# A change to a kernel

A Trainium2 kernel in Tile. Each change is traced through the code before it is run; then its result is given, and at the end why.

## The inputs

From the reference program:

~~~python
D_MODEL = 1024
BATCH = 1
SEQ = 512
DEPTH = 2
GRID_W = 64
CTX_LEN = 256
N_MIXERS = 2
N_HEADS = 16
N_KV_HEADS = 4
HEAD_DIM = 64
GROUP = N_HEADS // N_KV_HEADS
Q_WIDTH = N_HEADS * HEAD_DIM
KV_WIDTH = N_KV_HEADS * HEAD_DIM
WINDOW = 128
BLOCK = 128
SPAN = BLOCK + 2 * WINDOW
ROPE_BASE = 10000.0
AXIS_DIM = HEAD_DIM // 2
FOURIER_GROUPS = 4
FOURIER_GROUP_CH = D_MODEL // FOURIER_GROUPS
D_FF = 2816
N_MOD = 9
LN_EPS = 1e-5
ALPHA = (2.0 * DEPTH) ** 0.25
BETA = (8.0 * DEPTH) ** -0.25
NEG_INF = -1e30
N_ATTN_LAYERS = (DEPTH + N_MIXERS - 1) // N_MIXERS
N_FOURIER_LAYERS = (DEPTH + N_MIXERS - 2) // N_MIXERS
kernel_name = "hybrid_window_sink_gqa_fnet_macaron_deepnorm"
_drawn_inputs = setup_inputs
def setup_inputs(seed: int = 0) -> dict:
    key = jax.random.key(seed)
    ks = jax.random.split(key, 16)
    def nrm(k, shape, s):
        return jax.random.normal(k, shape, jnp.float32) * s
    qkv_w = Q_WIDTH + 2 * KV_WIDTH
    return {
        "x": nrm(ks[0], (BATCH, SEQ, D_MODEL), 1.0),
        "c": nrm(ks[1], (BATCH, D_MODEL), 1.0),
        "ctx": nrm(ks[2], (BATCH, CTX_LEN, D_MODEL), 1.0),
        "c_ctx": nrm(ks[3], (D_MODEL,), 1.0),
        "mod_w": nrm(ks[4], (DEPTH, D_MODEL, N_MOD * D_MODEL), D_MODEL ** -0.5),
        "mod_b": nrm(ks[5], (DEPTH, N_MOD * D_MODEL), 0.02),
        "ln_g": 1.0 + nrm(ks[6], (DEPTH, 3, D_MODEL), 0.02),
        "ln_b": nrm(ks[7], (DEPTH, 3, D_MODEL), 0.02),
        "ffn_wi": nrm(ks[8], (DEPTH, 2, D_MODEL, 2 * D_FF), D_MODEL ** -0.5),
        "ffn_wo": nrm(ks[9], (DEPTH, 2, D_FF, D_MODEL), BETA * D_FF ** -0.5),
        "attn_wqkv": nrm(ks[10], (N_ATTN_LAYERS, D_MODEL, qkv_w), D_MODEL ** -0.5),
        "attn_bqkv": nrm(ks[11], (N_ATTN_LAYERS, qkv_w), 0.02),
        "attn_wo": nrm(ks[12], (N_ATTN_LAYERS, Q_WIDTH, D_MODEL), BETA * Q_WIDTH ** -0.5),
        "attn_sink": nrm(ks[13], (N_ATTN_LAYERS, N_HEADS), 1.0),
        "fourier_wo": nrm(ks[14], (N_FOURIER_LAYERS, D_MODEL, D_MODEL), BETA * D_MODEL ** -0.5),
    }
def setup_inputs(seed=0):
    import zlib
    import numpy as np
    out = dict(_drawn_inputs(seed))
    spreads = {}
    factors = {'mod_b': 4.112, 'attn_bqkv': 8.0, 'attn_sink': 8.0}
    for name, (base, spread) in spreads.items():
        noise = np.random.default_rng([zlib.crc32(name.encode()), seed]).standard_normal(out[name].shape)
        drawn = base * np.exp(spread * noise) if base else spread * noise
        out[name] = __import__('jax').numpy.asarray(drawn.astype(out[name].dtype))
    for name, factor in factors.items():
        out[name] = (out[name] * factor).astype(out[name].dtype)
    return out
~~~

## The kernel

This version passes the check below. Parts that the changes do not touch are left out, as marked.

~~~python
import math
from contextlib import ExitStack
import numpy as np
import concourse.bass as bass
import concourse.tile as tile
from concourse import mybir
from concourse._compat import with_exitstack
F32 = mybir.dt.float32
F32R = mybir.dt.float32r
AF = mybir.ActivationFunctionType
ALU = mybir.AluOpType
P = 128
D = 1024
KC = D // P
SEQ = 512
NT = SEQ // P
CTX = 256
NCT = CTX // P
DFF = 2816
NF = DFF // P
NPAIR = NF
DEPTH = 2
HEADS = 16
KVH = 4
GRP = HEADS // KVH
HD = 64
FG = 4
FCH = D // FG
GRID_W = 64
ALPHA = float((2.0 * DEPTH) ** 0.25)
EPS = 1e-5
NEG = -1e30
RAW_AHEAD = 5
SPLIT_AHEAD = 3
TAIL = 4
HEAD = 6
HEAD_TURN = 2
HEAD_PE = 2
SLOTS = 37
PBUFS = 2
EVAC_DVE = (2,)
CORE_FETCH = 7
CORE_TILES = 5
class Pinned:
    def __init__(self, tc, engine):
        self.tc, self.engine, self.on = tc, engine, False
    def __getattr__(self, name):
        f = getattr(self.engine, name)
        def call(*args, **kw):
            ins = f(*args, **kw)
            if self.on:
                self.tc.keep_in_program_order(ins)
            return ins
        return call
class Engines:
    def __init__(self, tc):
        nc = tc.nc
        self.tensor, self.vector, self.scalar = (Pinned(tc, e) for e in (nc.tensor, nc.vector, nc.scalar))
        self.gpsimd, self.sync = nc.gpsimd, nc.sync
        self.tensor.on = True
    def pin(self, on):
        self.vector.on = self.scalar.on = on
class Emitter:
    def __init__(self, ctx, tc, ins, out):
        self.tc = tc
        self.nc = Engines(tc)
        self.ins = ins
        self.out = out
        self.pool = ctx.enter_context(tc.tile_pool(name="sb", bufs=1))
        self.psum = ctx.enter_context(
            tc.tile_pool(name="ps", bufs=4, space=bass.MemoryType.PSUM)
        )
        self.n = 0
    def name(self, s):
        self.n += 1
        return f"{s}_{self.n}"
    def const(self, shape, dtype, nm):
        return self.pool.tile(shape, dtype, tag=nm, name=nm, bufs=1)
    def slot(self, shape, dtype=F32, nm="s"):
        return self.pool.tile(shape, dtype, tag="slot", name=self.name(nm), bufs=SLOTS)
    def small(self, shape, nm="sm"):
        return self.pool.tile(shape, F32, tag="small", name=self.name(nm), bufs=24)
    def hbuf(self, shape, nm):
        return self.pool.tile(shape, F32R, tag="h", name=self.name(nm), bufs=2)
    def bank2(self, nm="ps"):
        return self.psum.tile([P, 1024], F32, tag="ps", name=self.name(nm), bufs=4)
    def mm(self, out, lhsT, rhs, start, stop):
        self.nc.tensor.matmul(out, lhsT, rhs, start=start, stop=stop)
    def turn(self, out, src):
        self.nc.tensor.transpose(out, src, self.ident)
    def split(self, hi, lo, src):
        self.nc.scalar.copy(hi, src)
        self.nc.vector.tensor_tensor(lo, src, hi.bitcast(F32), ALU.subtract)
    def mm3(self, out, s_hi, s_lo, m_hi, m_lo, start, stop):
        mm = self.mm
        mm(out, s_hi, m_hi, start=start, stop=False)
        mm(out, s_lo, m_hi, start=False, stop=False)
        mm(out, s_hi, m_lo, start=False, stop=stop)
    def plan(self, items):
        self.items = items
        self.raws = {}
        self.parts = {}
        self.n_raw = 0
        self.n_split = 0
        self.row_of = {}
    def load_raw(self, top):
        while self.n_raw < min(top, len(self.items)):
            r = self.slot([P, 1024], F32, "wr")
            self.nc.sync.dma_start(r, self.items[self.n_raw])
            self.raws[self.n_raw] = r
            self.n_raw += 1
    def gate_next(self):
        j = self.n_split
        self.load_raw(j + 1)
        row = self.row_of.pop(j, None)
        if row is not None:
            self.nc.vector.tensor_tensor(self.raws[j], self.raws[j], row, ALU.mult)
    def weights(self, i, ahead=SPLIT_AHEAD):
        top = len(self.items)
        while self.n_split < min(i + ahead + 1, top):
            self.load_raw(max(self.n_split + 1, i + max(RAW_AHEAD, ahead + 2) + 1))
            self.gate_next()
            j = self.n_split
            hi = self.slot([P, 1024], F32R, "wh")
            lo = self.slot([P, 1024], F32R, "wl")
            self.split(hi, lo, self.raws.pop(j))
            self.parts[j] = (hi, lo)
            self.n_split += 1
        return self.parts[i]
    def mod_plan(self, jobs):
        self.jobs = [(l, v, streams, k) for (l, v, streams) in jobs for k in range(KC)]
        self.mraw = {}
        self.n_mraw = 0
        self.n_job = 0
        self.acc = {}
        self.due = []
    def mod_reduce(self, l, v, s, a):
        nc = self.nc
        ps = self.bank2(nm="mp")
        for c in range(KC):
            self.turn(ps[:, c * P : (c + 1) * P], a[:, c * P : (c + 1) * P])
        col = self.col(l, s, v)
        t = self.small([P, KC], "mc")
        nc.vector.tensor_reduce(
            out=t, in_=ps.rearrange("p (c k) -> p c k", c=KC), axis=mybir.AxisListType.X, op=ALU.add
        )
        nc.vector.tensor_tensor(col, t, self.mod_b[l][:, v * KC : (v + 1) * KC], ALU.add)
    def mod_steps(self, n, ahead=2):
        nc = self.nc
        for _ in range(n):
            if self.n_job >= len(self.jobs):
                break
            while self.n_mraw < min(self.n_job + ahead + 1, len(self.jobs)):
                l, v, _, k = self.jobs[self.n_mraw]
                r = self.slot([P, 1024], F32, "mr")
# ... lines 156 to 163 left out
            for s in streams:
                sc = self.silu_c[:, s, k : k + 1]
                if k == 0:
                    a = self.slot([P, 1024], F32, "acc")
                    self.acc[s] = a
                    nc.vector.tensor_scalar(a, r, sc, None, ALU.mult)
                else:
                    a = self.acc[s]
                    nc.vector.scalar_tensor_tensor(a, r, sc, a, ALU.mult, ALU.add)
                if k == KC - 1:
                    self.due.append((self.n_job + 3, (l, v, s, self.acc.pop(s))))
    def mod_finish(self, upto):
        if upto > self.n_job:
            self.mod_steps(upto - self.n_job)
        while self.due:
            self.mod_reduce(*self.due.pop(0)[1])
    def col(self, l, s, v):
        return self.mod[l][s][:, v * KC : (v + 1) * KC]
    def affine_plain(self, l, s, j):
        G = self.small([P, KC], "G")
        self.nc.vector.tensor_scalar(G, self.col(l, s, 3 * j + 1), 1.0, None, ALU.add)
        return G, self.col(l, s, 3 * j)
    def affine_ln(self, l_ln, j_ln, l, s, j):
        nc = self.nc
        at = (l_ln * 3 + j_ln) * KC
        g = self.ln_g[:, at : at + KC]
        b = self.ln_b[:, at : at + KC]
        s1 = self.small([P, KC], "s1")
        G = self.small([P, KC], "G")
        B = self.small([P, KC], "B")
        nc.vector.tensor_scalar(s1, self.col(l, s, 3 * j + 1), 1.0, None, ALU.add)
        nc.vector.tensor_tensor(G, g, s1, ALU.mult)
        nc.vector.tensor_tensor(B, b, s1, ALU.mult)
        nc.vector.tensor_tensor(B, B, self.col(l, s, 3 * j), ALU.add)
        return G, B
    def gate_row(self, l, s, j, scale):
        nc = self.nc
        g = self.col(l, s, 3 * j + 2)
        ps = self.bank2(nm="gp")
        row = self.slot([P, 1024], F32, "gr")
        for c in range(KC):
            self.turn(
                ps[:, c * P : (c + 1) * P], g[:, c : c + 1].broadcast_to([P, P]))
        nc.scalar.activation(row, ps, AF.Copy, scale=scale)
        return row
    def fold(self, row, w0, n):
        for f in range(n):
            self.row_of[w0 + f] = row
    def ln_rows(self, l, j):
        rows = []
        for nm in ("ln_g_row", "ln_b_row"):
            r = self.slot([P, 1024], F32, nm)
            self.nc.sync.dma_start(r, self.ins[nm][l * 3 + j : l * 3 + j + 1].broadcast_to([P, D]))
            rows.append(r)
        return rows
    def norm_stage(self, st, t):
# ... lines 220 to 223 left out
        for h in range(2):
            sl = slice(h * 512, (h + 1) * 512)
            if "gate" in st:
                nc.vector.tensor_tensor(z[:, sl], y[:, sl], st["gate"][:, sl], ALU.mult)
                nc.vector.scalar_tensor_tensor(z[:, sl], x[:, sl], ALPHA, z[:, sl], ALU.mult, ALU.add)
            else:
                nc.vector.scalar_tensor_tensor(z[:, sl], x[:, sl], ALPHA, y[:, sl], ALU.mult, ALU.add)
            nc.vector.bn_stats(stats[:, h, :], z[:, sl])
        mv = self.small([P, 2], "mv")
        nc.vector.bn_aggr(mv, stats.rearrange("p a b -> p (a b)"))
        ve = self.small([P, 1], "ve")
        nc.vector.tensor_scalar(ve, mv[:, 1:2], EPS, None, ALU.add)
        rs = self.small([P, 1], "rs")
        nc.gpsimd.tensor_tensor(rs, ve, self.mhalf[:, 0:1], ALU.pow)
        if st["affine"] is None:
            st["n"][t] = (z, mv, rs)
            return
        nm = self.small([P, 1], "nm")
        nc.vector.scalar_tensor_tensor(nm, mv[:, 0:1], -1.0, rs, ALU.mult, ALU.mult)
        nc.scalar.activation(z, z, AF.Identity, bias=nm, scale=rs)
        st["n"][t] = z
    def flip_stage(self, st, t):
        nc = self.nc
        n = st["n"][t]
        G, B = st["affine"]
        ps = self.bank2(nm="tp")
        for c in range(KC):
            self.turn(ps[:, c * P : (c + 1) * P], n[:, c * P : (c + 1) * P])
        ht = self.slot([P, KC, P], F32, "ht")
        for c in range(KC):
            src = ps[:, c * P : (c + 1) * P]
            if c < KC // 2:
                nc.scalar.activation(ht[:, c], src, AF.Identity, bias=B[:, c : c + 1], scale=G[:, c : c + 1])
            else:
                nc.vector.tensor_scalar(ht[:, c], src, G[:, c : c + 1], B[:, c : c + 1], ALU.mult, ALU.add)
        for (hi, lo, k0, k1) in st["h"]:
            sl = slice(t * P, (t + 1) * P)
            self.split(hi[:, :, sl], lo[:, :, sl], ht[:, k0:k1])
    def keep_stage(self, st, t):
        nc = self.nc
        g, b = st["rows"]
        n, x = st["n"].pop(t), st["x"][t]
        nc.pin(True)
        nc.vector.tensor_tensor(x, n, g, ALU.mult)
        nc.vector.tensor_tensor(x, x, b, ALU.add)
        nc.pin(False)
    def out_stage(self, st, t):
        nc = self.nc
        g, b = st["rows"]
        (z, mv, rs), x = st["n"].pop(t), st["x"][t]
        for h in range(2):
            sl = slice(h * 512, (h + 1) * 512)
            nc.vector.scalar_tensor_tensor(z[:, sl], z[:, sl], mv[:, 0:1], g[:, sl], ALU.subtract, ALU.mult)
            nc.vector.scalar_tensor_tensor(x[:, sl], z[:, sl], rs, b[:, sl], ALU.mult, ALU.add)
            nc.sync.dma_start(self.out[t * P : (t + 1) * P, sl], x[:, sl])
    def ffn_up(self, pairs, h, N, quota, us, first=None, halves=False, late=None, held=None):
        nc = self.nc
        per = 1024 // N
        held = held or {}
        def ops(k):
            for hi, lo, k0, k1 in h:
                if k0 <= k < k1:
                    return hi[:, k - k0], lo[:, k - k0]
        def products(p, ps, sl):
            for half in range(2):
                if pairs[p][half] is None:
                    continue
                w_hi, w_lo = self.weights(pairs[p][half])
                o = ps[:, half * 512 + sl.start : half * 512 + sl.stop]
                for k in range(KC):
                    ws = slice(k * P, (k + 1) * P)
                    hh, hl = ops(k)
                    self.mm3(o, w_hi[:, ws], w_lo[:, ws], hh[:, sl], hl[:, sl], k == 0, k == KC - 1)
        def gated(p, ps):
            if p % per == 0:
                us.append(self.slot([P, per, N], F32, "u"))
            u = us[-1][:, p % per]
            sg = self.slot([P, N], F32, "sg")
            nc.scalar.activation(sg, ps[:, :N], AF.Silu)
            nc.vector.tensor_tensor(u, ps[:, 512 : 512 + N], sg, ALU.mult)
        p_late = NPAIR - 2
        p_first = 2
        start = self.n_job
        for p in range(NPAIR):
            if p == 0 and halves:
                for q in range(p_first):
                    held[q] = self.bank2(nm="up")
                    products(q, held[q], slice(0, N // 2))
                    if q == 0:
                        first[0]()
                for q in range(p_first):
                    products(q, held[q], slice(N // 2, N))
            elif p == 1 and first is not None and not halves:
                first[0]()
            if p == p_first + 1 and first is not None:
                first[1]()
            if p == p_late:
                late()
            if p in held:
                ps = held.pop(p)
                if not halves or p >= p_first:
                    products(p, ps, slice(0, N))
            else:
                ps = self.bank2(nm="up")
                products(p, ps, slice(0, N))
            gated(p, ps)
            if quota and p < p_late:
                goal = start + -(-quota * (p + 1) // p_late)
                self.mod_steps(goal - self.n_job)
    def project(self, w0, nf, stat, st, ntok, mid=None, keep=True):
        mm = self.mm
        st["y"] = {}
        st["n"] = {}
        ss = {}
        def one(f, t, halfs=(0, 1)):
            w_hi, w_lo = self.parts[w0 + f]
            s_hi, s_lo = ss[f]
            if t not in st["y"]:
                st["y"][t] = self.bank2(nm="y")
            y = st["y"][t]
            sl = slice(t * P, (t + 1) * P)
            for i, (s, w) in enumerate(((s_hi, w_hi), (s_hi, w_lo), (s_lo, w_hi))):
                for half in halfs:
                    cs = slice(half * 512, (half + 1) * 512)
                    mm(y[:, cs], s[:, sl], w[:, cs], start=(f == 0 and i == 0), stop=(f == nf - 1 and i == 2))
        body = nf - TAIL
        for f in range(body):
            self.weights(w0 + f, ahead=max(SPLIT_AHEAD, min(TAIL + 4, SPLIT_AHEAD + f - (body - 6))))
            ss[f] = stat(f)
            if f == body // 2 and mid is not None:
                mid()
            for t in range(ntok):
                one(f, t)
            self.parts.pop(w0 + f)
        for f in range(body, nf):
            self.weights(w0 + f, ahead=nf + 3 - f)
            ss[f] = stat(f)
        flips = []
        for t in range(ntok):
            for half in range(2):
                for f in range(body, nf):
                    one(f, t, (half,))
            self.norm_stage(st, t)
            if st["affine"] is None:
                self.out_stage(st, t)
                continue
            flips.append(t)
            if t > 0:
                self.flip_stage(st, flips.pop(0))
        for f in range(body, nf):
            self.parts.pop(w0 + f)
        def flip():
            self.flip_stage(st, flips.pop(0))
        def keeps():
            if keep:
                for t in range(ntok):
                    self.keep_stage(st, t)
        return flip, keeps
    def halves_of(self, us, N, count=NF):
        per = 1024 // N
        cache = {}
        def stat(f):
            i = f // per
            if i not in cache:
                n = min(per, count - i * per)
                hi = self.slot([P, per, N], F32R, "uh")
                lo = self.slot([P, per, N], F32R, "ul")
                self.split(hi[:, :n], lo[:, :n], us[i][:, :n])
                cache[i] = (hi, lo)
            hi, lo = cache[i]
            return hi[:, f % per], lo[:, f % per]
        return stat
    def new_h(self, nm):
        hi = self.hbuf([P, KC, SEQ], nm + "h")
        lo = self.hbuf([P, KC, SEQ], nm + "l")
        return [(hi, lo, 0, KC)]
    def half_step(self, ups, down, h, x, N, l, s, j, nxt, quota, first=None, halves=False, held=None, mid=None, out_h=None, keep=True, fold=True):
        us = []
        stat = self.halves_of(us, N)
        st = {}
        def late():
            self.mod_finish(self.n_job)
            gate = self.gate_row(l, s, j, 0.5)
            if fold:
                self.fold(gate, down, NF)
            else:
                st["gate"] = gate
            stat(0)
        self.ffn_up(ups, h, N, quota, us, first=first, halves=halves, late=late, held=held)
        st["x"] = x() if callable(x) else x
        def middle():
            if mid is not None:
                mid()
            if keep:
                st["rows"] = self.ln_rows(l, j)
        st["affine"] = None if nxt is None else self.affine_ln(l, j, nxt[0], s, nxt[1])
        if nxt is not None:
            st["h"] = out_h() if out_h is not None else self.new_h("h")
        rest = self.project(down, NF, stat, st, N // P, mid=middle, keep=keep)
        return rest, st
    def head(self):
        nc = self.nc
        ins = self.ins
        sync = nc.sync
        h = self.new_h("h0")
        hi, lo = h[0][0], h[0][1]
        banks = [self.bank2(nm="up") for _ in range(3)]
        scratch = self.bank2(nm="ms")
        G = self.const([P, KC], F32, "G0")
        raws, xts, ws = {}, {}, {}
        def load(k):
            raws[k] = []
            for i in range(2):
                r = self.slot([P, 4, 256], F32, "m0")
                sync.dma_start(r, ins["mod_head"][k, i])
                raws[k].append(r)
            if k % 2 == 0:
                xts[k // 2] = self.slot([P, 2, SEQ], F32, "xt")
                sync.dma_start(xts[k // 2], ins["xT"][k // 2])
            ws[k] = self.slot([P, HEAD * P], F32, "wr")
            sync.dma_start(ws[k], ins["wi_head"][k])
        accs = {}
        n_dve = KC - HEAD_PE
        def gather(k, part):
# ... lines 448 to 451 left out
            for i in range(cut if part else 0, n_dve if part else cut):
                r = raws[k][i // 4][:, i % 4]
                sc = self.silu_c[:, 0, i : i + 1]
                a = acc[:, i % 2]
                if i < 2:
                    nc.vector.tensor_scalar(a, r, sc, None, ALU.mult)
                else:
                    nc.vector.scalar_tensor_tensor(a, r, sc, a, ALU.mult, ALU.add)
            if part == 1:
                nc.vector.tensor_tensor(acc[:, 0], acc[:, 0], acc[:, 1], ALU.add)
        def reduce(k):
            at = (k % 2) * 512
            acc = accs.pop(k)
            for j in range(2):
                o = scratch[:, at + j * 256 + P : at + j * 256 + P + 1]
                for i in range(n_dve, KC):
                    self.mm(o, raws[k][i // 4][:, i % 4, j * P : (j + 1) * P], self.silu_c[:, 0, i : i + 1], i == n_dve, i == KC - 1)
            for j in range(2):
                self.turn(scratch[:, at + j * 256 : at + j * 256 + P], acc[:, 0, j * P : (j + 1) * P])
        def columns(k):
            at = (k % 2) * 512
            t = self.small([P, 2], "mc")
            nc.vector.tensor_reduce(
                out=t, in_=scratch[:, at : at + 512].rearrange("p (c k) -> p c k", c=2)[:, :, : P + (HEAD_PE > 0)],
                axis=mybir.AxisListType.X, op=ALU.add,
            )
            cols = slice(k, k + KC + 1, KC)
            nc.vector.tensor_tensor(mod[:, cols], t, self.mod_b[0][:, cols], ALU.add)
            nc.vector.tensor_scalar(G[:, k : k + 1], mod[:, KC + k : KC + k + 1], 1.0, None, ALU.add)
        parts = {}
        def w_split(k):
            wh = self.slot([P, HEAD * P], F32R, "wh")
            wl = self.slot([P, HEAD * P], F32R, "wl")
            nc.scalar.copy(wh, ws[k])
            (nc.vector.tensor_tensor(wl, ws[k], wh.bitcast(F32), ALU.subtract))
            parts[k] = (wh, wl)
        def h_split(k):
            src = xts[k // 2][:, k % 2]
            nc.scalar.activation(src, src, AF.Identity, bias=mod[:, k : k + 1], scale=G[:, k : k + 1])
            nc.scalar.copy(hi[:, k], src)
            (nc.vector.tensor_tensor(lo[:, k], src, hi[:, k].bitcast(F32), ALU.subtract))
        def products(k, m0, m1):
            wh, wl = parts[k]
            for m in range(m0, m1):
                cs = slice(m * P, (m + 1) * P)
                o = banks[m // 2][:, (m % 2) * 512 : (m % 2 + 1) * 512]
                self.mm3(o, wh[:, cs], wl[:, cs], hi[:, k], lo[:, k], k == 0, k == KC - 1)
# ... lines 499 to 529 left out
    def constants(self):
        nc, ins, sync = self.nc, self.ins, self.nc.sync
        self.ident = self.const([P, P], F32, "ident")
        sync.dma_start(self.ident, ins["ident"])
        self.mhalf = self.const([P, 1], F32, "mhalf")
        nc.vector.memset(self.mhalf, -0.5)
        self.mod_b, self.mod = [], []
        for l in range(DEPTH):
            b = self.const([P, 9 * KC], F32, f"mod_b{l}")
            sync.dma_start(b, ins["mod_b"][l])
            self.mod_b.append(b)
            self.mod.append([self.const([P, 9 * KC], F32, f"mod{l}_{s}") for s in range(2 if l == 0 else 1)])
    def run(self):
# ... lines 543 to 551 left out
        def add(*aps):
            at = len(items)
            items.extend(aps)
            return at
        def ffn_items(i, head=0):
            ups = []
            for p in range(NPAIR):
                pair = []
                for s in range(2):
                    pair.append(None if 2 * p + s < head else add(wi[i, p, s]))
                ups.append(tuple(pair))
            return ups, add(*[wo[i, f] for f in range(NF)])
# ... lines 564 to 569 left out
        w_l2 = ffn_items(2)
        w_t1 = add(ins["dft1"])
        w_t2 = add(*[ins["dft2"][i] for i in range(4)])
        w_fo = add(*[ins["fourier_wo"][k] for k in range(KC)])
# ... lines 574 to 580 left out
        h, held = self.head()
# ... lines 582 to 586 left out
        def load_x():
            for t in range(NT):
                r = self.slot([P, D], F32, "x")
                sync.dma_start(r, ins["x"][t])
                x.append(r)
            return x
        ch = []
        def ctx_input():
            cxt = []
            for i in range(2):
                r = self.slot([P, 4, CTX], F32, "cxt")
                sync.dma_start(r, ins["ctxT"][i])
                cxt.append(r)
            G, B = self.affine_plain(0, 1, 0)
            for i in range(2):
                hi = self.slot([P, 4, CTX], F32R, "chh")
                lo = self.slot([P, 4, CTX], F32R, "chl")
                for k in range(4):
                    kk = 4 * i + k
                    src = cxt[i][:, k]
                    nc.vector.tensor_scalar(src, src, G[:, kk : kk + 1], B[:, kk : kk + 1], ALU.mult, ALU.add)
                self.split(hi, lo, cxt[i])
                ch.append((hi, lo, 4 * i, 4 * i + 4))
        rest, st = self.half_step(
            w_l0[0], w_l0[1], h, load_x, SEQ, 0, 0, 0, (0, 1), 5 * KC, held=held, mid=ctx_input
        )
        h1 = st["h"]
        def load_cx():
            cx = []
            for t in range(NCT):
                r = self.slot([P, D], F32, "cx")
                sync.dma_start(r, ins["ctx"][t])
                cx.append(r)
            return cx
        def ctx_h():
            return [
                (self.slot([P, 4, CTX], F32R, "c2h"), self.slot([P, 4, CTX], F32R, "c2l"), 4 * i, 4 * i + 4)
                for i in range(2)
            ]
        rest, st = self.half_step(
            w_c0[0], w_c0[1], ch, load_cx, CTX, 0, 1, 0, (0, 1), 3 * KC, first=rest, out_h=ctx_h, keep=False, fold=False
        )
        self.fold(self.gate_row(0, 0, 1, 1.0), w_ao, KC)
        oT = self.attention(w_kv, w_q, w_ao, h1, st["h"], rest)
        st = dict(x=x)
        st["affine"] = self.affine_ln(0, 1, 0, 0, 2)
        st["h"] = self.new_h("h")
        def rows_01():
            st["rows"] = self.ln_rows(0, 1)
        rest = self.project(w_ao, KC, self.halves_of(oT, SEQ, KC), st, NT, mid=rows_01)
        rest, st = self.half_step(
            w_l1[0], w_l1[1], st["h"], x, SEQ, 0, 0, 2, (1, 0), 5 * KC, first=rest, halves=True
        )
        rest, st = self.half_step(
            w_l2[0], w_l2[1], st["h"], x, SEQ, 1, 0, 0, (1, 1), 5 * KC, first=rest, halves=True
        )
        self.fold(self.gate_row(1, 0, 1, 1.0), w_fo, KC)
        fT = self.fourier(w_t1, w_t2, w_fo, st["h"], rest)
        st = dict(x=x)
        st["affine"] = self.affine_ln(1, 1, 1, 0, 2)
        st["h"] = self.new_h("h")
        keeps = rest[1]
        def rows_11():
            keeps()
            st["rows"] = self.ln_rows(1, 1)
        rest = self.project(w_fo, KC, self.halves_of(fT, SEQ, KC), st, NT, mid=rows_11)
        rest, st = self.half_step(
            w_l3[0], w_l3[1], st["h"], x, SEQ, 1, 0, 2, None, 0, first=rest, halves=True
        )
    def rope(self, src, tab_c, tab_s, nh):
        nc = self.nc
        ab = self.slot([P, 2, nh * HD], F32, "ra")
        a, b = ab[:, 0], ab[:, 1]
        s3 = src.rearrange("p (h d) -> p h d", d=HD)
        nc.vector.tensor_tensor(
            a.rearrange("p (h d) -> p h d", d=HD), s3,
            tab_c.unsqueeze(1).broadcast_to([P, nh, HD]), ALU.mult,
        )
        s5 = src.rearrange("p (h a t d) -> p h a t d", h=nh, a=2, t=2)
        b5 = b.rearrange("p (h a t d) -> p h a t d", h=nh, a=2, t=2)
        t4 = tab_s.rearrange("p (a t d) -> p a t d", a=2, t=2)
        for i in range(2):
            nc.vector.tensor_tensor(
                b5[:, :, :, i], s5[:, :, :, 1 - i],
                t4[:, :, i].unsqueeze(1).broadcast_to([P, nh, 2, HD // 4]), ALU.mult,
            )
        nc.vector.tensor_tensor(a, a, b, ALU.add)
        return a
    def attention(self, w_kv, w_q, w_ao, h1, ch, rest):
# ... lines 676 to 678 left out
        mm = self.mm
        tabs = self.slot([P, 4, NT, HD], F32, "rope")
        sync.dma_start(tabs, ins["rope"])
        bkv = self.slot([P, 512], F32, "bkv")
        sync.dma_start(bkv, ins["b_qkv"][:, D:].broadcast_to([P, 512]))
        def h_ops(t, k):
            for hi, lo, k0, k1 in (h1 if t < NT else ch):
                if k0 <= k < k1:
                    c = (t if t < NT else t - NT) * P
                    return hi[:, k - k0, c : c + P], lo[:, k - k0, c : c + P]
        KX = [self.slot([P, 2, SEQ], F32R, f"K{g}") for g in range(KVH)]
        KC_ = [self.slot([P, 2, 2, CTX], F32R, f"KC{g}") for g in range(KVH // 2)]
        V = []
        def kv_post(tp, ps):
            V.append(self.slot([P, 2, KVH, 2 * HD], F32, "V"))
            kv = self.slot([P, 2, 512], F32, "kvb")
            for tt in range(2):
                nc.vector.tensor_tensor(kv[:, tt], ps[:, tt * 512 : (tt + 1) * 512], bkv, ALU.add)
            kks = []
            for tt in range(2):
                t = 2 * tp + tt
                kr = kv[:, tt, :256]
                if t < NT:
                    kr = self.rope(kr, tabs[:, 0, t], tabs[:, 1, t], KVH)
                kk2 = self.slot([P, 2, KVH, 2, HD], F32, "kk2")
                k4 = kr.rearrange("p (h d) -> p h d", d=HD)
                for r in range(2):
                    nc.scalar.copy(kk2[:, 0, :, r].bitcast(F32R), k4)
                for r in range(2):
                    nc.vector.tensor_tensor(kk2[:, 1, :, r], k4, kk2[:, 0, :, r], ALU.subtract)
                kks.append(kk2)
            for tt in range(2):
                v4 = kv[:, tt, 256:512].rearrange("p (h d) -> p h d", d=HD).unsqueeze(2)
                nc.scalar.copy(
                    V[tp][:, tt].rearrange("p h (r d) -> p h r d", r=2), v4.broadcast_to([P, KVH, 2, HD])
                )
            return tp, kks
        def kv_flip(tp, kks, tt):
            t = 2 * tp + tt
            flip = self.bank2(nm="kt")
            for g in range(KVH):
                for part in range(2):
                    self.turn(
                        flip[:, (g * 2 + part) * P : (g * 2 + part + 1) * P],
                        kks[tt][:, part, g].rearrange("p r d -> p (r d)"),
                    )
            for g in range(KVH):
                src = flip[:, g * 256 : (g + 1) * 256].rearrange("p (r q) -> p r q", r=2)
                if t < NT:
                    dst = KX[g][:, :, t * P : (t + 1) * P]
                else:
                    dst = KC_[g // 2][:, g % 2, :, (t - NT) * P : (t - NT + 1) * P]
                nc.scalar.copy(dst, src)
        Q = {}
        def q_bias(tp, i, ps):
            qb = self.slot([P, 2, 512], F32, "qb")
            for tt in range(2):
                nc.vector.tensor_tensor(
                    qb[:, tt], ps[:, tt * 512 : (tt + 1) * 512], bq[:, i * 512 : (i + 1) * 512], ALU.add
                )
            return tp, i, qb, {}
        def q_rope(tp, i, qb, q2s, tt):
            t = 2 * tp + tt
            qr = self.rope(qb[:, tt], tabs[:, 2, t], tabs[:, 3, t], 8)
            q2 = self.slot([P, 8, 2, HD], F32, "q2")
            src = qr.rearrange("p (h d) -> p h d", d=HD)
            nc.scalar.copy(q2[:, :, 0].bitcast(F32R), src)
            nc.vector.tensor_tensor(q2[:, :, 1], src, q2[:, :, 0], ALU.subtract)
            q2s[tt] = q2
        def q_post(tp, i, ps):
            q = q_bias(tp, i, ps)
            for tt in range(2):
                q_rope(*q, tt)
            return q
        def q_flip(tp, i, qb, q2s, tt):
            flip = self.bank2(nm="qt")
            for j in range(8):
                self.turn(flip[:, j * P : (j + 1) * P], q2s[tt][:, j].rearrange("p r d -> p (r d)"))
            q = self.slot([P, 8, P], F32R, "Q")
            nc.scalar.copy(q, flip.rearrange("p (j q) -> p j q", q=P))
            Q[2 * tp + tt, i] = q
        bq = None
        def group(tp, w0, last=False, between=None):
            ps = self.bank2(nm="qkv")
            for tt in range(2):
                for kp in range(KC // 2):
                    w_hi, w_lo = self.weights(w0 + kp, ahead=3 - kp + (kp if last and tt else 0))
                    for kk in range(2):
                        k = 2 * kp + kk
                        ws = slice(kk * 512, (kk + 1) * 512)
                        s_hi, s_lo = h_ops(2 * tp + tt, k)
                        self.mm3(
                            ps[:, tt * 512 : (tt + 1) * 512], s_hi, s_lo, w_hi[:, ws], w_lo[:, ws],
                            k == 0, k == KC - 1,
                        )
                if tt == 0 and between is not None:
                    between()
            if last:
                self.weights(w0 + 3, ahead=4)
            return ps
        flip, keeps = rest
        nc.pin(True)
        ps = group(0, w_kv)
        flip()
        k0 = kv_post(0, ps)
        ps = group(1, w_kv, between=lambda: kv_flip(*k0, 0))
        kv_flip(*k0, 1)
        k1 = kv_post(1, ps)
        ps = group(2, w_kv, last=True, between=lambda: kv_flip(*k1, 0))
        kv_flip(*k1, 1)
        bq = self.slot([P, D], F32, "bq")
        sync.dma_start(bq, ins["b_qkv"][:, :D].broadcast_to([P, D]))
        k2 = kv_post(2, ps)
        ps = group(0, w_q[0], between=lambda: kv_flip(*k2, 0))
        kv_flip(*k2, 1)
        q00 = q_post(0, 0, ps)
        ps = group(1, w_q[0], last=True, between=lambda: q_flip(*q00, 0))
        q_flip(*q00, 1)
        q10 = q_post(1, 0, ps)
        mask = self.slot([P, 896], F32, "mask")
        sync.dma_start(mask, ins["mask"])
        sink = self.const([P, HEADS], F32, "sink")
        sync.dma_start(sink, ins["sink"].broadcast_to([P, HEADS]))
        oT = []
        def scores(g, b):
            lo_t, hi_t = max(b - 1, 0), min(b + 1, NT - 1)
            nw = (hi_t - lo_t + 1) * P
            win = [KX[g][:, part, lo_t * P : lo_t * P + nw] for part in range(2)]
            cx = [KC_[g // 2][:, g % 2, part] for part in range(2)]
            w_t = list(range(lo_t, hi_t + 1))
            c_t = list(range(NT, NT + NCT))
            segs = [(cx, CTX), (win, nw)] if b == NT - 1 else [(win, nw), (cx, CTX)]
            keys = c_t + w_t if b == NT - 1 else w_t + c_t
            total = nw + CTX
            m0 = {0: 384, NT - 1: 0}.get(b, 256)
            c0 = 512 - segs[0][1]
            mx, nm, sm, es = (self.small([P, GRP], x) for x in ("mx", "nm", "sum", "es"))
            pr = self.pool.tile([P, GRP, 640], F32, tag="p", name=self.name("p"), bufs=PBUFS)
            s_l = [pr[:, j, :total] for j in range(GRP)]
            def expo(j):
                hd = g * GRP + j
                nc.vector.tensor_scalar(nm[:, j : j + 1], mx[:, j : j + 1], -1.0, None, ALU.mult)
                nc.scalar.activation(s_l[j], s_l[j], AF.Exp, bias=nm[:, j : j + 1], accum_out=sm[:, j : j + 1])
                if j % 2 == 1:
                    pair = slice(j - 1, j + 1)
                    nc.vector.tensor_tensor(es[:, pair], sink[:, hd - 1 : hd + 1], nm[:, pair], ALU.add)
                    nc.scalar.activation(es[:, pair], es[:, pair], AF.Exp)
            for j in range(GRP):
                hd = g * GRP + j
                q = Q[b, hd // 8][:, hd % 8]
                ps = self.bank2(nm="s")
                off = c0
                for (kp, n) in segs:
                    o = ps[:, off : off + n]
                    mm(o, q, kp[0], start=True, stop=False)
                    mm(o, q, kp[1], start=False, stop=True)
                    off += n
                nc.vector.tensor_tensor_reduce(
# ... lines 837 to 868 left out
        def values(g, b, keys, pT, o):
            nk = len(keys)
            if o is None:
                o = self.bank2(nm="o")[:, :512]
            for i, kt in enumerate(keys):
                mm(o, V[kt // 2][:, kt % 2, g], pT[i], start=(i == 0), stop=(i == nk - 1))
            tok = slice(b * P, (b + 1) * P)
            for r in range(2):
                rs = slice(r * HD, (r + 1) * HD)
                src = o[rs].rearrange("p (c r q) -> p c r q", c=2, r=2)[:, :, r]
                nc.scalar.copy(oT[g][rs, :, tok], src)
# ... lines 880 to 886 left out
        for n, (g, b) in enumerate(steps):
# ... lines 888 to 891 left out
            if b == 0 and g > 0:
                oT.append(self.slot([P, 2, SEQ], F32, "oT"))
            if n + 2 < len(steps):
                due.append(scores(*steps[n + 2]))
            if 0 < n < 5:
                q_flip(*(q01 if n < 3 else q11), (n - 1) % 2)
            if fetch:
                self.weights(self.n_split, ahead=0)
            values(*t)
            if n == 0:
                q11 = q_bias(1, 1, ps1)
            if n < 4:
                q_rope(*(q01 if n < 2 else q11), n % 2)
        nc.pin(False)
        return oT
    def fourier(self, w_t1, w_t2, w_fo, h, rest):
        nc = self.nc
        hi, lo = h[0][0], h[0][1]
        half = FCH // 2
        nq = half * 2 + 2
        t1h, t1l = self.weights(w_t1)
        ab = {}
        nyq = self.slot([P, NT, P], F32, "nyq")
        nc.vector.memset(nyq, 0.0)
        ab = {}
        nc.pin(True)
        for t in range(NT):
            pss = []
            for gp in range(FG // 2):
                ps = self.bank2(nm="ab")
                pss.append(ps)
                for gg in range(2):
                    for kk in range(2):
                        k = 4 * gp + 2 * gg + kk
                        ts = slice(t * P, (t + 1) * P)
                        cs = slice(kk * 512, kk * 512 + nq)
                        self.mm3(
                            ps[:, gg * 512 : gg * 512 + nq], hi[:, k, ts], lo[:, k, ts],
                            t1h[:, cs], t1l[:, cs], kk == 0, kk == 1,
                        )
            if t == 1:
                rest[0]()
            for gp in range(FG // 2):
                if t % 2 == 0:
                    ab[gp, t // 2] = (
                        self.slot([P, 2, 2, 2 * half], F32R, "ah"), self.slot([P, 2, 2, 2 * half], F32R, "al"),
                    )
                ah, al = ab[gp, t // 2]
                p3 = pss[gp].rearrange("p (g c) -> p g c", g=2)
                at = 64 * gp
                nc.scalar.copy(nyq[:, t, at : at + 33 : 32], p3[:, :, 2 * half])
                self.split(ah[:, t % 2], al[:, t % 2], p3[:, :, : 2 * half])
        ny = (self.slot([P, NT, P], F32R, "nyh"), self.slot([P, NT, P], F32R, "nyl"))
        self.split(ny[0], ny[1], nyq)
        t2 = [self.weights(w_t2 + i, ahead=3 - i) for i in range(4)]
        zero = self.slot([1, 256], F32, "zero")
        nc.vector.memset(zero, 0.0)
        nh = SEQ // 2
        n2 = nh + 2
        def along(o, part, ops):
            for t in range(NT):
                th, tl = t2[2 * part + t // 2]
                cs = slice((t % 2) * 512, (t % 2) * 512 + n2)
                s_hi, s_lo = ops(t)
                self.mm3(o, s_hi, s_lo, th[:, cs], tl[:, cs], t == 0, t == NT - 1)
        XX = self.pool.tile([P, FG, 2, SEQ], F32, tag="h", name=self.name("X"), bufs=2)
        banks = []
        for gr in range(FG):
            ps = self.bank2(nm="f")
            banks.append(ps)
            for part in range(2):
                cs = slice(part * half, (part + 1) * half)
                def ops(t):
                    ah, al = ab[gr // 2, t // 2]
                    return ah[:, t % 2, gr % 2, cs], al[:, t % 2, gr % 2, cs]
                along(ps[:, part * 512 : part * 512 + n2], part, ops)
            qs = self.slot([P, nh], F32, "qs")
            nc.scalar.copy(qs, ps[:, 512 : 512 + nh])
            X = XX[:, gr]
            for i, (near, far) in enumerate(((ALU.subtract, ALU.add), (ALU.add, ALU.subtract))):
                nc.vector.tensor_tensor(X[:, i, :nh], ps[:, :nh], qs, near)
                nc.vector.tensor_tensor(X[:, i, nh + 1 :], ps[:, nh - 1 : 0 : -1], qs[:, nh - 1 : 0 : -1], far)
            nc.scalar.copy(X[:, :, nh : nh + 1], ps[:, nh : nh + 1].unsqueeze(1).broadcast_to([P, 2, 1]))
            self.weights(w_fo + gr, ahead=0)
        pn = self.bank2(nm="pn")
        along(pn[:, :n2], 0, lambda t: (ny[0][:, t], ny[1][:, t]))
        for gr in range(FG):
            row = pn[32 * gr : 32 * gr + 1]
            nc.scalar.copy(XX[0:1, gr, 1, : nh + 1], row[:, : nh + 1])
            nc.vector.tensor_tensor(XX[0:1, gr, 1, nh + 1 :], row[:, nh - 1 : 0 : -1], zero[:, : nh - 1], ALU.add)
        nc.pin(False)
        return [XX[:, gr] for gr in range(FG)]
@with_exitstack
def kernel_body(ctx: ExitStack, tc: tile.TileContext, ins, out):
    Emitter(ctx, tc, ins, out).run()
def _constants():
    i = np.arange(P)
    a = np.zeros((P, P), np.float32)
    nxt = np.where(i[None, :] <= i[:, None], 0.0, NEG).astype(np.float32)
    prv = np.where(i[None, :] >= i[:, None], 0.0, NEG).astype(np.float32)
    z2 = np.zeros((P, 256), np.float32)
    mask = np.concatenate([z2, prv, a, nxt, z2], axis=1)
    axis = HD // 2
    tok = np.arange(SEQ)
    inv = (np.float32(10000.0) ** (-np.arange(0, axis, 2, dtype=np.float32) / np.float32(axis))).astype(np.float32)
    row = (tok // GRID_W).astype(np.float32)
    col = (tok % GRID_W).astype(np.float32)
    tc, tsn = [], []
    for pos in (row, col):
        ang = (pos[:, None] * inv).astype(np.float32).astype(np.float64)
        c, s = np.cos(ang), np.sin(ang)
        tc += [c, c]
        tsn += [-s, s]
# ... lines 1005 to 1007 left out
    rope = np.stack([tc, tsn, tc * sc, tsn * sc])
    rope = rope.reshape(4, NT, P, HD).transpose(2, 0, 1, 3)
    def dft(n):
        j = np.arange(n)
        ang = 2.0 * np.pi * ((j[:, None] * j[None, :]) % n) / n
        return np.cos(ang) / math.sqrt(n), np.sin(ang) / math.sqrt(n)
    half = FCH // 2
    c1, s1 = dft(FCH)
    t1 = np.zeros((FCH, 512))
    t1[:, :half] = c1[:, :half]
    t1[:, half : 2 * half] = s1[:, :half]
    t1[:, 2 * half] = c1[:, half]
    t1 = t1.reshape(2, P, 512).transpose(1, 0, 2)
    nh = SEQ // 2
    t2 = np.zeros((2, SEQ, 512))
    for i, tab in enumerate(dft(SEQ)):
        t2[i, :, : nh + 1] = tab[:, : nh + 1]
    t2 = t2.reshape(2, 2, 2, P, 512).transpose(0, 1, 3, 2, 4)
    return {
# ... lines 1027 to 1034 left out
    def cols(a):
        n = a.shape[0]
        return a.reshape(n, -1, P).transpose(0, 2, 1)
# ... lines 1038 to 1057 left out
    first = m["wi"][0].reshape(2 * NF, P, KC, P)[:HEAD]
# ... lines 1059 to 1070 left out
def kernel(**inputs):
# ... lines 1072 to 1075 left out
    for name, a in _layout(inputs).items():
        arrays[f"in_{name}_dram"] = a
        aps[name] = nc.dram_tensor(f"in_{name}_dram", a.shape, mybir.dt.from_np(a.dtype), kind="ExternalInput").ap()
    out = nc.dram_tensor("out_0_dram", (SEQ, D), F32, kind="ExternalOutput").ap()
# ... lines 1080 to 1084 left out
~~~

## The check

Each version is built for the chip and then run in the instruction-level simulator with its race detector on. The run must end, and the outputs must be finite and agree with the reference within bounds. A version can fail by a data race, a semaphore race, a deadlock, NaN or inf, wrong values, a read of memory that it has not written, or a refusal by the build. The simulator fills memory that was never written with NaN and refuses most reads of bytes that still belong to an earlier tile. Tile gives a tile its slot at its first write; tiles of one tag take their slots in the order in which the code first writes them, while other ready work may be reordered; a deadlock over slots is found when the kernel is built.

## Change 1, to the kernel above

~~~diff
--- before.py
+++ after.py
@@ -30,7 +30,6 @@
 ALPHA = float((2.0 * DEPTH) ** 0.25)
 EPS = 1e-5
 NEG = -1e30
-RAW_AHEAD = 5
 SPLIT_AHEAD = 3
 TAIL = 4
 HEAD = 6
@@ -38,7 +37,7 @@
 HEAD_PE = 2
 SLOTS = 37
 PBUFS = 2
-EVAC_DVE = (2,)
+EVAC_DVE = ()
 CORE_FETCH = 7
 CORE_TILES = 5
 class Pinned:
@@ -114,11 +113,11 @@
         self.load_raw(j + 1)
         row = self.row_of.pop(j, None)
         if row is not None:
-            self.nc.vector.tensor_tensor(self.raws[j], self.raws[j], row, ALU.mult)
+            self.nc.gpsimd.tensor_tensor(self.raws[j], self.raws[j], row, ALU.mult)
     def weights(self, i, ahead=SPLIT_AHEAD):
         top = len(self.items)
         while self.n_split < min(i + ahead + 1, top):
-            self.load_raw(max(self.n_split + 1, i + max(RAW_AHEAD, ahead + 2) + 1))
+            self.load_raw(max(self.n_split + 1, i + ahead + 3))
             self.gate_next()
             j = self.n_split
             hi = self.slot([P, 1024], F32R, "wh")
@@ -249,16 +248,20 @@
         ps = self.bank2(nm="tp")
         for c in range(KC):
             self.turn(ps[:, c * P : (c + 1) * P], n[:, c * P : (c + 1) * P])
+        half = KC // 2
         ht = self.slot([P, KC, P], F32, "ht")
         for c in range(KC):
             src = ps[:, c * P : (c + 1) * P]
-            if c < KC // 2:
+            if c < half:
                 nc.scalar.activation(ht[:, c], src, AF.Identity, bias=B[:, c : c + 1], scale=G[:, c : c + 1])
             else:
                 nc.vector.tensor_scalar(ht[:, c], src, G[:, c : c + 1], B[:, c : c + 1], ALU.mult, ALU.add)
-        for (hi, lo, k0, k1) in st["h"]:
-            sl = slice(t * P, (t + 1) * P)
-            self.split(hi[:, :, sl], lo[:, :, sl], ht[:, k0:k1])
+        sl = slice(t * P, (t + 1) * P)
+        for k in range(0, KC, half):
+            for (hi, lo, k0, k1) in st["h"]:
+                a, b = max(k0, k), min(k1, k + half)
+                if a < b:
+                    self.split(hi[:, a - k0 : b - k0, sl], lo[:, a - k0 : b - k0, sl], ht[:, a:b])
     def keep_stage(self, st, t):
         nc = self.nc
         g, b = st["rows"]
@@ -397,7 +400,7 @@
         hi = self.hbuf([P, KC, SEQ], nm + "h")
         lo = self.hbuf([P, KC, SEQ], nm + "l")
         return [(hi, lo, 0, KC)]
-    def half_step(self, ups, down, h, x, N, l, s, j, nxt, quota, first=None, halves=False, held=None, mid=None, out_h=None, keep=True, fold=True):
+    def half_step(self, ups, down, h, x, N, l, s, j, nxt, quota, first=None, halves=False, held=None, mid=None, out_h=None, keep=True, fold=True, more=None):
         us = []
         stat = self.halves_of(us, N)
         st = {}
@@ -408,6 +411,8 @@
                 self.fold(gate, down, NF)
             else:
                 st["gate"] = gate
+            if more is not None:
+                self.fold(self.gate_row(*more[0], 1.0), more[1], KC)
             stat(0)
         self.ffn_up(ups, h, N, quota, us, first=first, halves=halves, late=late, held=held)
         st["x"] = x() if callable(x) else x
@@ -638,9 +643,8 @@
             w_l1[0], w_l1[1], st["h"], x, SEQ, 0, 0, 2, (1, 0), 5 * KC, first=rest, halves=True
         )
         rest, st = self.half_step(
-            w_l2[0], w_l2[1], st["h"], x, SEQ, 1, 0, 0, (1, 1), 5 * KC, first=rest, halves=True
+            w_l2[0], w_l2[1], st["h"], x, SEQ, 1, 0, 0, (1, 1), 5 * KC, first=rest, halves=True, more=((1, 0, 1), w_fo)
         )
-        self.fold(self.gate_row(1, 0, 1, 1.0), w_fo, KC)
         fT = self.fourier(w_t1, w_t2, w_fo, st["h"], rest)
         st = dict(x=x)
         st["affine"] = self.affine_ln(1, 1, 1, 0, 2)
@@ -649,7 +653,7 @@
         def rows_11():
             keeps()
             st["rows"] = self.ln_rows(1, 1)
-        rest = self.project(w_fo, KC, self.halves_of(fT, SEQ, KC), st, NT, mid=rows_11)
+        rest = self.project(w_fo, KC, fT, st, NT, mid=rows_11)
         rest, st = self.half_step(
             w_l3[0], w_l3[1], st["h"], x, SEQ, 1, 0, 2, None, 0, first=rest, halves=True
         )
@@ -779,8 +783,8 @@
         flip, keeps = rest
         nc.pin(True)
         ps = group(0, w_kv)
+        k0 = kv_post(0, ps)
         flip()
-        k0 = kv_post(0, ps)
         ps = group(1, w_kv, between=lambda: kv_flip(*k0, 0))
         kv_flip(*k0, 1)
         k1 = kv_post(1, ps)
@@ -941,6 +945,10 @@
                 at = 64 * gp
                 nc.scalar.copy(nyq[:, t, at : at + 33 : 32], p3[:, :, 2 * half])
                 self.split(ah[:, t % 2], al[:, t % 2], p3[:, :, : 2 * half])
+            if t == 1:
+                self.weights(w_t2 + 3, ahead=0)
+            elif t > 1:
+                self.weights(w_fo + t - 2, ahead=0)
         ny = (self.slot([P, NT, P], F32R, "nyh"), self.slot([P, NT, P], F32R, "nyl"))
         self.split(ny[0], ny[1], nyq)
         t2 = [self.weights(w_t2 + i, ahead=3 - i) for i in range(4)]
@@ -955,10 +963,11 @@
                 s_hi, s_lo = ops(t)
                 self.mm3(o, s_hi, s_lo, th[:, cs], tl[:, cs], t == 0, t == NT - 1)
         XX = self.pool.tile([P, FG, 2, SEQ], F32, tag="h", name=self.name("X"), bufs=2)
-        banks = []
+        stat = self.halves_of([XX[:, gr] for gr in range(FG)], SEQ, KC)
+        pn = self.bank2(nm="pn")
+        along(pn[:, :n2], 0, lambda t: (ny[0][:, t], ny[1][:, t]))
         for gr in range(FG):
             ps = self.bank2(nm="f")
-            banks.append(ps)
             for part in range(2):
                 cs = slice(part * half, (part + 1) * half)
                 def ops(t):
@@ -972,15 +981,13 @@
                 nc.vector.tensor_tensor(X[:, i, :nh], ps[:, :nh], qs, near)
                 nc.vector.tensor_tensor(X[:, i, nh + 1 :], ps[:, nh - 1 : 0 : -1], qs[:, nh - 1 : 0 : -1], far)
             nc.scalar.copy(X[:, :, nh : nh + 1], ps[:, nh : nh + 1].unsqueeze(1).broadcast_to([P, 2, 1]))
-            self.weights(w_fo + gr, ahead=0)
-        pn = self.bank2(nm="pn")
-        along(pn[:, :n2], 0, lambda t: (ny[0][:, t], ny[1][:, t]))
-        for gr in range(FG):
             row = pn[32 * gr : 32 * gr + 1]
-            nc.scalar.copy(XX[0:1, gr, 1, : nh + 1], row[:, : nh + 1])
-            nc.vector.tensor_tensor(XX[0:1, gr, 1, nh + 1 :], row[:, nh - 1 : 0 : -1], zero[:, : nh - 1], ALU.add)
+            nc.scalar.copy(X[0:1, 1, : nh + 1], row[:, : nh + 1])
+            nc.vector.tensor_tensor(X[0:1, 1, nh + 1 :], row[:, nh - 1 : 0 : -1], zero[:, : nh - 1], ALU.add)
+            if gr > 0:
+                stat(2 * gr - 2)
         nc.pin(False)
-        return [XX[:, gr] for gr in range(FG)]
+        return stat
 @with_exitstack
 def kernel_body(ctx: ExitStack, tc: tile.TileContext, ins, out):
     Emitter(ctx, tc, ins, out).run()
~~~

### Trace

1. The hunks in order.
 - `RAW_AHEAD` goes, and `EVAC_DVE` becomes `()`.
 - `gate_next` moves the in-place multiply of `raws[j]` to GpSimd.
 - `weights` loads raws up to `i + ahead + 3` (tag "slot", 37 slots of 4 KiB).
 - `flip_stage` splits `ht` in two halves of four chunks.
 - `half_step` gains `more`. For l2 it builds the `w_fo` gate row inside `late()`, and the later fold goes.
 - `attention` calls `kv_post(0, ps)` before `flip()`.
 - `fourier` splits `w_t2+3`, `w_fo`, `w_fo+1` inside the t loop, computes `pn` first, writes row 0 of each group in the gr loop, and calls `stat(2 * gr - 2)`. It returns `stat`, which `project` receives.

2. Names. The only printed use of `RAW_AHEAD` was in `weights`, and it is replaced. `EVAC_DVE` is used in lines left out; an empty tuple is still a tuple, and nothing more is assumed.

3. GpSimd operands. `raws[j]` and `row` are both [128,1024] F32 in "slot", an SBUF tag. The Trainium skill's PSUM page bars GpSimd from PSUM, and none is used here. The writers are the sync DMA for the raw and `nc.scalar.activation(row, ps, ...)` for the row; the reader is `split`. These are cross-engine dependencies on tiles, which Tile orders with semaphores. Could a Q7 core read a partition written by another core's earlier Pool work? Neither input is Pool-written, and each raw is gated once because `row_of.pop` removes the row. Closed.

4. Load depth. With ahead=3 the old bound was i+6 and the new one is i+6. With ahead=7 both are i+10. With ahead=0 it was i+6 and is now i+3. `n_split + 1` still guarantees that the raw exists, and `gate_next` calls `load_raw(j + 1)`. Pressure only falls.

5. `flip_stage`. For (hi, lo, 0, 8): k=0 gives a,b=0,4; k=4 gives 4,8; all chunks are covered. For the context tiles (0,4) and (4,8): k=0 gives 0:4 of the first, and the second has a=b=4 and is skipped. At k=4 the first is skipped, and the second takes `hi[:, 0:4]` from `ht[:, 4:8]`. Complete and non-overlapping.

6. The gate row in `late()`. Is column 5 of layer 1 written by then? Job order is in `run`, partly left out. However, `late()` starts with `self.mod_finish(self.n_job)`, and after it `if quota and p < p_late` stops further steps. The old call after `half_step` therefore saw exactly the same columns. Is the fold early enough? The l2 tail splits up to w0+nf+3 = `w_t2+2`, and `w_fo` = w_t1+5, so it is unsplit. Closed.

7. Slots in l2 with the extra row.
 - At p=21: x 4, u 11, gate rows 2, stat 2, parts 8, raws 3, sg 1 = 31.
 - At f=17, ahead=8: nine parts 18, raws 3, ss 2, u 2, x 4, rows 2, gate rows 2 = 33.
 - In the tail: parts 16, raws 2, ss 4, z 4, x 4, rows 2, row 1, ht 1 = 34.

 All are below 37. The allocation of z itself is in `norm_stage`, partly left out; one per token is taken.

8. `attention` order. `kv_post(0)` reads only `ps`, `bkv` and `tabs`. The flip writes context token tile 1, first read in `group(2)`, which stays after it. Slots: x 4, row 1, tabs and bkv 2, context h 4, parts 8, raws 2, `mr` raws 2, z 1, V 1, kv 1, two `ra`, two `kk2` = 30. The `ht` follows and fits. PSUM: group `ps` then `tp`, two of four tiles.

9. `fourier`, t loop. Held throughout: x 4, z 4 (keeps run in `rows_11`), rows 2, gate row 1 = 11, plus `nyq` = 12. On entry n_split = w_t2+3, with raws `w_t2+3` and `w_fo`.
 - t=0: t1 2, t2 6, ab 4, raws 2: 26.
 - t=1: the flip adds `ht` 1. Then t2 8, raws 3: 12+2+8+4+3 = 29.
 - t=2: ab 8, fo parts 2, raws fo0..fo2 3: 12+2+8+8+2+3 = 35.
 - t=3: t1 is past its last matmul. 12+8+8+4+3 = 35.

 Afterwards 34 remain; `nyh` and `nyl` make 36, then `nyq` is freed (35), and `zero` gives 36. Is this a slot cycle? No: every allocation finds at most 36 live in program order, and none waits on a later instruction.

10. The gr loop. After `pn` the ny pair is freed: 34, and qs makes 35. At gr=1 the four `ab[0,*]` tiles end after the matmuls: 30, qs 31, `stat(0)` 33 at most. At gr=3 the other four go. `stat(4)` stays below that.

11. PSUM. `pn` lives over all four groups, and each `ps` is freed after its reads, so two are needed in order out of four. `pn` is a separate tile, thus separate banks, so a later start flag in `ps` cannot clear it. Its reads at partition 32*gr find the columns `at = 64 * gp`, `at+32`, set by `nyq`.

12. Data before read. `stat(2*gr-2)` maps to i=gr-1 and reads `XX[:, gr-1]`, whose two halves, column nh and row 0 were all written in the previous trip. Row 0 of part 1 is written after the full-partition writes, as an overlap within one tile. `stat(6)` for group 3 is first called in `project` at f=6, after the loop. The cache then returns i=0..2 for f=0..5. Shapes [128,2,512] match per=2.

13. `t2 = [self.weights(w_t2 + i, ahead=3 - i) ...]` finds n_split = w_fo+2 and returns stored parts. Project f=0 uses ahead=5 and splits fo2..fo5: 11+12+6+3 = 32. At f=1: fo1..fo7 14, ss 6, raws 3, x, z and rows 10 = 33. At f=2: 16 parts, ss 4, raws 3, x, z and rows 10 = 33. Then the keeps release z before new ones. The XX tile in tag "h" takes a buffer after the last t-loop matmul. The next `lo` needs XX freed, and all `stat` calls precede the first flip. No cycle.

14. Weighing. No fault was found on the printed lines. The riskiest change is the fuller slot pool in `fourier`, 36 of 37 at `nyl` and again at `zero`. It is closed by t1's last matmul at t=3 and by the shorter `i + ahead + 3` prefetch. The forecast is a pass, with the remaining doubt in unseen lines and the narrow slot margin.

Verdict before the run: it passes the check (chance of passing: 85 in 100).

### Result

The version passed the check.

## Why change 1 passed

A near version deadlocked:

~~~text
DeadlockException: Deadlock detected!
Tile wl_1981_12903 (needed by I-12905, InstTensorTensor from kernel.py::50) is waiting for a slot of tag 'slot' of pool 'sb' (bufs=37); all of that tag's slots are held by ah_1954_12748, ah_1956_12753, ah_1970_12850, ah_1972_12855, al_1955_12749, al_1957_12754, al_1971_12851, al_1973_12856, gr_1801_11706, ln_b_row_1869_12169, ln_g_row_1868_12167, nyq_1951_12720, wh_1907_12422, wh_1913_12458, wh_1915_12462, wh_1966_12820, wh_1975_12863, wh_1980_12902, wl_1908_12423, wl_1914_12459, wl_1916_12463, wl_1967_12821, wl_1976_12864, wr_1962_12812, wr_1963_12814, wr_1964_12816, wr_1965_12818, wr_1974_12 [cut]
[cut]
~~~

From that version to this one:

~~~diff
--- before.py
+++ after.py
@@ -31,5 +31,4 @@
 EPS = 1e-5
 NEG = -1e30
-RAW_AHEAD = 5
 SPLIT_AHEAD = 3
 TAIL = 4
@@ -119,5 +118,5 @@
         top = len(self.items)
         while self.n_split < min(i + ahead + 1, top):
-            self.load_raw(max(self.n_split + 1, i + max(RAW_AHEAD, ahead + 2) + 1))
+            self.load_raw(max(self.n_split + 1, i + ahead + 3))
             self.gate_next()
             j = self.n_split
~~~

The place where the near version broke is the `fourier` token loop, where `self.weights(w_fo + t - 2, ahead=0)` splits weights while `x`, `z`, all `ah`/`al` and the `t2` parts are live. The bound `i + ahead + 3` keeps it right.

At t=3, x 4, z 4, rows 2, `gr` 1, `nyq` 1, `t2` 8, `ah`/`al` 8 and two `w_fo` pairs 4 make 32. Raws `w_fo+1` to `w_fo+3` add 3, giving 35 of 37.

With `max(RAW_AHEAD, ahead + 2) + 1` the bound for ahead=0 is i+6, so raws `w_fo+1` to `w_fo+6` are live: six. The same sum is then 38.

The message agrees: it prints four `ah`, four `al`, `gr`, two rows, `nyq`, six `wh` and five `wl`, 23 slots. The 14 left fit six `wr`, four x and four z, though part of that list is cut.

`wl_1981`, likely the low half of `w_fo+1`, then has no slot. Its raw is released only by the subtract that must write `wl_1981`, and the other holders are freed by later work. The rule, from the message and code, is that all tiles of tag 'slot' share 37 slots.

The trace in hindsight. The decisive steps are 4, which finds i+6 against i+3 at ahead=0, and 9, which counts 35 at t=2 and t=3 and 36 at `nyl` and `zero`. Both recount correctly.

Step 7 counts one slot too many twice. At p=21 `stat(0)` has already split `us[0]`, so ten `u` tiles are live and the sum is 30. At f=17 the row for `down` was last used at item w0+21, so one gate row is live and the sum is 32. Both errors are on the safe side.

Step 10 leaves out `stat(2)` at gr=2, where 35 are live; this still fits. Steps 2, 6 and 7 touch left-out lines: the use of `EVAC_DVE`, the job order in `run`, and z in `norm_stage`. The pass settles the doubt over the narrow slot margin for the build. It also settles these unseen lines for the check only; a chip run is not run.

To carry over. When weight splits with `ahead=0` are moved into a stretch where a shared tag is nearly full, evaluate the prefetch bound at that `ahead` and count the live slots at the `lo` write, with its raw still held.
